# A change to a kernel

A Trainium2 kernel in Tile for eight cores. Each change is traced through the code before it is run; then its result is given, and at the end why.

## The inputs

From the reference program:

~~~python
D_MODEL = 1024
BATCH = 1
SEQ = 512
DEPTH = 1
HEAD_DIM = 64
N_FOX_HEADS = 8
N_SB_HEADS = 8
FOX_WIDTH = N_FOX_HEADS * HEAD_DIM
SB_WIDTH = N_SB_HEADS * HEAD_DIM
IN_COLS = 3 * FOX_WIDTH + N_FOX_HEADS + 3 * SB_WIDTH + 2 * D_MODEL
D_FF = 2816
CONV_WIDTH = 3
Q_BLOCK = 128
LN_EPS = 1e-5
N_MOD = 6
DEEPNORM_ALPHA = (2.0 * DEPTH) ** 0.25
DEEPNORM_BETA = (8.0 * DEPTH) ** -0.25
ATTN_SCALE = HEAD_DIM ** -0.5
kernel_name = "fox_stickbreak_gated_hybrid_deepnorm_adaln"
_drawn_inputs = setup_float32
def setup_float32(seed: int = 0) -> dict:
    key = jax.random.key(0)
    ks = jax.random.split(key, 17)
    f32 = jnp.float32
    d = D_MODEL
    nrm = lambda k, shape, s: jax.random.normal(k, shape, f32) * s
    return {
        "x": nrm(ks[0], (BATCH, SEQ, d), 1.0),
        "c": nrm(ks[1], (BATCH, d), 1.0),
        "w_ada": nrm(ks[2], (d, N_MOD * d), 0.1 * d ** -0.5),
        "b_ada": nrm(ks[3], (N_MOD * d,), 0.01),
        "w_in": nrm(ks[4], (d, IN_COLS), d ** -0.5),
        "b_forget": jnp.linspace(1.0, 5.0, N_FOX_HEADS, dtype=f32) + nrm(ks[5], (N_FOX_HEADS,), 0.1),
        "w_fox_proj": nrm(ks[6], (FOX_WIDTH, d), FOX_WIDTH ** -0.5),
        "w_sb_proj": nrm(ks[7], (SB_WIDTH, d), SB_WIDTH ** -0.5),
        "w_o": nrm(ks[8], (d, d), DEEPNORM_BETA * d ** -0.5),
        "ln1_g": 1.0 + nrm(ks[9], (d,), 0.02),
        "ln1_b": nrm(ks[10], (d,), 0.02),
        "w_up": nrm(ks[11], (d, 2 * D_FF), d ** -0.5),
        "conv_w": nrm(ks[12], (CONV_WIDTH, 2 * D_FF), CONV_WIDTH ** -0.5),
        "conv_b": nrm(ks[13], (2 * D_FF,), 0.01),
        "w_down": nrm(ks[14], (D_FF, d), DEEPNORM_BETA * D_FF ** -0.5),
        "ln2_g": 1.0 + nrm(ks[15], (d,), 0.02),
        "ln2_b": nrm(ks[16], (d,), 0.02),
    }
def setup_float32(seed=0):
    import zlib
    import numpy as np
    out = dict(_drawn_inputs(seed))
    spreads = {}
    factors = {'b_ada': 6.635,
     'ln1_g': 2.728,
     'ln1_b': 2.798,
     'conv_b': 8.0,
     'ln2_g': 2.859,
     'ln2_b': 2.858}
    for name, (base, spread) in spreads.items():
        noise = np.random.default_rng([zlib.crc32(name.encode()), seed]).standard_normal(out[name].shape)
        drawn = base * np.exp(spread * noise) if base else spread * noise
        out[name] = __import__('jax').numpy.asarray(drawn.astype(out[name].dtype))
    for name, factor in factors.items():
        out[name] = (out[name] * factor).astype(out[name].dtype)
    return out
def setup_inputs():
    return {k: jnp.asarray(v).astype(jnp.bfloat16) for k, v in setup_float32(0).items()}
~~~

## The kernel

This version passes the check below.

~~~python
import concourse.bass as bass
import concourse.tile as tile
from concourse import mybir
BF = mybir.dt.bfloat16
F32 = mybir.dt.float32
A = mybir.AluOpType
AF = mybir.ActivationFunctionType
X = mybir.AxisListType.X
G = [list(range(8))]
ALPHA = 2.0 ** 0.25
EPS = 1e-5
BIG = 1e30
KT = [(0, 128), (128, 128), (256, 96)]
def input_shard_spec():
    return {}
def kernel(tc, ins, outs):
    nc = tc.nc
    with (
        tc.sbuf_pool(name="sb", bufs=1) as pool,
        tc.psum_pool(name="ps", bufs=8) as pp,
        tc.tile_pool(name="dr", bufs=1, space=bass.MemoryType.DRAM) as dpool,
        tc.manual_schedule(),
    ):
        body(tc, nc, ins, outs, pool, pp, dpool)
def body(tc, nc, ins, outs, pool, pp, dpool):
    x, w_ada, w_in, w_up = ins["x"], ins["w_ada"], ins["w_in"], ins["w_up"]
    def T(shape, dt, name, tag=None):
        return pool.tile(shape, dt, name=name, tag=tag or name)
    def P(name, dt=F32, shape=(128, 512)):
        return pp.tile(list(shape), dt, tag="ps", name=name)
    def block(outs_, n):
        return tc.collective(replica_groups=G, shared_outs=outs_, sems=n)
    def gather(dst, src, pat):
        with block([dst], 1) as cc:
            inc = cc.remote_dma_broadcast_einops(dst, src, remote_sem=cc.sems[0], repeat=pat)
            cc.wait_inc(cc.sems[0], inc, acquire=[dst])
    pid = nc.partition_id()
    sp, act, pl, ve, te = nc.sync, nc.scalar, nc.gpsimd, nc.vector, nc.tensor
    DEP = mybir.DependencyInfo(mybir.DependencyClass.Sync, mybir.DependencyReason.DATA)
    dmas = []
    def late(out, in_, back=4):
        i = sp.dma_start(out=out, in_=in_)
        if len(dmas) >= back:
            tc.add_manual_dep(i.ins, dmas[-back].ins.name, DEP, reason="load window")
        dmas.append(i)
        return i
    c1 = T([128, 1], BF, "c1")
    act.dma_start(out=c1[:], in_=ins["c"][0, bass.ds(pid * 128, 128)].unsqueeze(1))
    wada = T([128, 2048], BF, "wada")
    sp.dma_start(out=wada[:], in_=w_ada[bass.ds(pid * 128, 128), 0:2048])
    b16 = T([16, 128], BF, "b16")
    act.dma_start(out=b16[:], in_=ins["b_ada"][0:2048].rearrange("(k p) -> k p", p=128))
    xt = T([128, 4, 1024], BF, "xt", "b0")
    for t in range(4):
        (sp if t < 2 else act).dma_start(out=xt[:, t, :], in_=x[0, t * 128:(t + 1) * 128, :])
    nc.scalar.preload_act_table_set("sigmoid_and_others")
    wqk = T([128, 8, 4, 64], BF, "wqk")
    wvf = T([128, 8, 129], BF, "wvf")
    wg = T([128, 8, 256], BF, "wg")
    def wsl(off, n, mul):
        return w_in[:, bass.ds(pid * mul + off, n)].rearrange("(k p) c -> p k c", p=128)
    ident = T([128, 128], BF, "ident")
    pl.memset(ident[:], 0.0)
    pl.affine_select(ident[:], ident[:], [[-1, 128]], A.not_equal, 1.0, 0, 1)
    ones = T([128, 512], BF, "ones")
    ve.memset(ones[:], 1.0)
    epst = T([128, 1], F32, "epst")
    ve.memset(epst[:], EPS)
    id8 = T([16, 16], BF, "id8")
    ve.tensor_scalar(id8[:], ident[0:16, 0:16], 0.125, None, op0=A.mult)
    crow = T([8, 128], BF, "crow")
    pl.dma_start(out=crow[:], in_=ins["c"][0, :].rearrange("(k p) -> k p", p=128))
    cwr = T([8, 352], BF, "cwr")
    for j in range(2):
        pl.dma_start(out=cwr[4 * j:4 * j + 3, :], in_=ins["conv_w"][:, bass.ds(pid * 352 + 2816 * j, 352)])
        pl.dma_start(out=cwr[4 * j + 3:4 * j + 4, :], in_=ins["conv_b"][bass.ds(pid * 352 + 2816 * j, 352)].unsqueeze(0))
    bfor = T([1, 1], BF, "bfor")
    pl.dma_start(out=bfor[:], in_=ins["b_forget"][bass.ds(pid, 1)].unsqueeze(0))
    brow = T([4, 128], BF, "brow")
    pl.dma_start(out=brow[:], in_=ins["b_ada"][bass.ds(pid * 512 + 2048, 512)].rearrange("(k p) -> k p", p=128))
    mfox = T([128, 128], BF, "mfox")
    pl.memset(mfox[:], 0.0)
    pl.affine_select(mfox[:], mfox[:], [[-1, 128]], A.is_ge, BIG, 0, 1)
    msb = T([128, 128], BF, "msb")
    pl.memset(msb[:], 0.0)
    pl.affine_select(msb[:], msb[:], [[-1, 128]], A.is_gt, BIG, 0, 1)
    pair = T([128, 4, 32], F32, "pair")
    npair = T([128, 4, 32], F32, "npair")
    for a in range(4):
        s = slice(32 * a, 32 * a + 32)
        ve.tensor_scalar(pair[s], ident[s, s].unsqueeze(1).to_broadcast([32, 4, 32]), 1.0 / 1024, None, op0=A.mult)
    ve.tensor_scalar(npair[:], pair[:], -1.0, None, op0=A.mult)
    sel2 = T([4, 2, 64], BF, "sel2")
    for jj in range(2):
        for h2 in range(2):
            ve.tensor_copy(sel2[:, jj, 32 * h2:32 * h2 + 32], ident[0:4, 2 * h2 + jj:2 * h2 + jj + 1].to_broadcast([4, 32]))
    tsel = T([128, 2, 32], BF, "tsel")
    t16 = T([128, 16], F32, "t16")
    ve.tensor_reduce(t16[:], ident[:].rearrange("p (r q) -> p q r", q=16), axis=X, op=A.add)
    for j in range(2):
        ve.tensor_copy(tsel[:, j, j::2], t16[:])
        ve.memset(tsel[:, j, 1 - j::2], 0.0)
    TtA = T([128, 387], F32, "TtA")
    TtB = [T([128, 385], F32, "TtB0"), T([128, 513], F32, "TtB1")]
    for tl, col in ((TtA, 128), (TtA, 385), (TtB[0], 384), (TtB[1], 512)):
        ve.memset(tl[:, col:col + 1], 1.0)
    def busy(ps, n):
        for w in range(n):
            te.matmul(ps[:], lhsT=ident[:], rhs=ones[:], start=True, stop=True)
    warm = P("warm")
    busy(warm, 10)
    mps = P("mps")
    te.matmul(mps[:, 0:16], lhsT=b16[:], rhs=id8[:], start=True, stop=False)
    for j in range(16):
        te.matmul(mps[:, j:j + 1], lhsT=wada[:, j * 128:(j + 1) * 128], rhs=c1[:], start=False, stop=(j == 15))
    mcol = T([128, 16], F32, "mcol")
    mc = ve.tensor_copy(mcol[:], mps[:, 0:16])
    md = T([128, 8, 16], F32, "md")
    gather(md[:], mcol[:], "R p f -> S p R f")
    wdma = []
    for n, (dst, src) in enumerate((
            (wqk[:, :, 0, :], wsl(0, 64, 64)), (wqk[:, :, 1, :], wsl(1544, 64, 64)),
            (wqk[:, :, 2, :], wsl(512, 64, 64)), (wqk[:, :, 3, :], wsl(2056, 64, 64)),
            (wvf[:, :, 128:129], wsl(1536, 1, 1)))):
        i = sp.dma_start(out=dst, in_=src)
        wdma.append(i)
    late(wvf[:, :, 0:64], wsl(1024, 64, 64))
    late(wvf[:, :, 64:128], wsl(2568, 64, 64))
    for j in range(2):
        late(wg[:, 4 * j:4 * j + 4, :], wsl(3080, 256, 256)[:, 4 * j:4 * j + 4, :])
    U0 = T([128, 512], BF, "U0")
    pl.memset(U0[:], 1.0)
    pl.affine_select(U0[:], U0[:], [[1, 512]], A.is_ge, 0.0, 0, -1)
    sel = T([4, 128], BF, "sel")
    pl.memset(sel[:], 1.0)
    pl.affine_select(sel[:], sel[:], [[1, 128]], A.is_ge, 0.0, 0, -32)
    pl.affine_select(sel[:], sel[:], [[-1, 128]], A.is_ge, 0.0, 31, 32)
    hb = [T([128, 2, 514], BF, f"hb{t}") for t in range(3)]
    for t in range(3):
        pl.memset(hb[t][:, :, 0:2], 0.0)
    wadr = T([128, 8, 512], BF, "wadr", "b3")
    wadr_src = w_ada[:, bass.ds(pid * 512 + 2048, 512)].rearrange("(k p) c -> p k c", p=128)
    for j in range(4):
        late(wadr[:, 2 * j:2 * j + 2, :], wadr_src[:, 2 * j:2 * j + 2, :])
    wp = T([128, 2, 4, 1024], BF, "wp")
    for j in range(2):
        for b, nm in enumerate(("w_fox_proj", "w_sb_proj")):
            late(wp[64 * j:64 * j + 64, b], ins[nm][256 * j:256 * j + 256, :].rearrange("(q a) c -> q a c", a=4))
    xo = T([128, 2, 256], BF, "xo")
    xos = x[0, :, :].rearrange("(g q) c -> q g c", g=2)[bass.ds(pid * 32, 32)]
    for h in range(4):
        pl.dma_start(out=xo[32 * h:32 * h + 32], in_=xos[:, :, 256 * h:256 * h + 256])
    gR = T([4, 4, 256], BF, "gR")
    for m, nm in enumerate(("ln1_g", "ln1_b", "ln2_g", "ln2_b")):
        pl.dma_start(out=gR[:, m, :], in_=ins[nm][:].rearrange("(h c) -> h c", h=4))
    uT = T([128, 8, 512], BF, "uT", "b2")
    xps = [P("xps", BF, [128, 1024]) for kk in range(4)]
    for t in range(4):
        for k in range(8):
            o = (k % 2) * 512 + t * 128
            i = te.transpose(xps[k // 2][:, o:o + 128], xt[:, t, k * 128:k * 128 + 128], ident[:])
        if t == 2:
            xtr = i
    tc.add_manual_dep(wdma[1].ins, mc.ins.name, DEP, reason="exchange first")
    tc.add_manual_dep(wdma[2].ins, xtr.ins.name, DEP, reason="exchange first")
    cps = P("cps", BF, [128, 1024])
    te.transpose(cps[:, 0:8], crow[:], ident[0:8, 0:8])
    for t, (o, m) in enumerate(KT):
        te.transpose(cps[0:m, 8 + t * 8:16 + t * 8], cwr[:, o:o + m], ident[0:8, 0:8])
    cT = T([128, 8], BF, "cT")
    cwc = T([128, 3, 8], F32, "cwc")
    act.copy(cT[:], cps[:, 0:8])
    act.copy(cwc[:, 0:2, :], cps[:, 8:24].rearrange("p (a b) -> p a b", a=2))
    act.copy(cwc[0:96, 2, :], cps[0:96, 24:32])
    pq, pk = P("pq"), P("pk")
    busy(pq, 4)
    ms = T([128, 16], F32, "ms")
    ve.tensor_reduce(ms[:], md[:].rearrange("p r f -> p f r"), axis=X, op=A.add)
    ve.tensor_scalar(ms[:, 8:16], ms[:, 8:16], 1.0, None, op0=A.add)
    for k in (0, 2, 1, 3, 4, 5, 7, 6):
        src = xps[k // 2][:, (k % 2) * 512:(k % 2) * 512 + 512]
        if k in (2, 3, 7):
            act.activation(uT[:, k, :], src, AF.Identity, bias=ms[:, k:k + 1], scale=ms[:, 8 + k:9 + k])
        else:
            ve.tensor_scalar(uT[:, k, :], src, ms[:, 8 + k:9 + k], ms[:, k:k + 1], op0=A.mult, op1=A.add)
    ks = (0, 2, 1, 3, 4, 5, 7, 6)
    cnt = [0, 0]
    for w in (0, 0, 0, 0, 1, 1, 0, 1, 1, 0, 1, 0, 1, 0, 1, 1):
        n = cnt[w]
        cnt[w] += 1
        k = ks[n]
        te.matmul((pq, pk)[w][:], lhsT=wqk[:, k, 2 * w:2 * w + 2, :].rearrange("p a b -> p (a b)"), rhs=uT[:, k, :], start=(n == 0), stop=(n == 7))
    Q = T([128, 512], BF, "Q")
    K = T([128, 512], BF, "K")
    for a in range(2):
        act.activation(Q[:, 256 * a:256 * a + 256], pq[:, 256 * a:256 * a + 256], AF.Copy, scale=-0.125)
        ve.tensor_copy(K[:, 256 * a:256 * a + 256], pk[:, 256 * a:256 * a + 256])
    az = T([128, 4], F32, "az")
    lf = T([128, 4], F32, "lf")
    lhi = T([128, 4], BF, "lhi")
    llo = T([128, 4], BF, "llo")
    cumB = T([128, 512], F32, "cumB")
    gps = {}
    zA = P("zA")
    zB = [P("zB0"), P("zB1")]
    offA = [(0, 0, 128), (1, 128, 256)]
    def zmm(ps, o, i, half, mask):
        n = 128 * (i + 1)
        hs = slice(64 * half, 64 * half + 64)
        te.matmul(ps[:, o:o + n], lhsT=Q[hs, 128 * i:n], rhs=K[hs, 0:n], start=True, stop=False)
        te.matmul(ps[:, o + 128 * i:o + n], lhsT=ident[:], rhs=mask[:], start=False, stop=True)
    omA = T([128, 384], F32, "omA")
    omB = [T([128, 384], F32, "omB0"), T([128, 512], F32, "omB1")]
    zmm(zA, 0, 0, 1, msb)
    zmm(zA, 128, 1, 1, msb)
    act.activation(omA[:], zA[:, 0:384], AF.Sigmoid)
    zmm(zB[0], 0, 2, 1, msb)
    act.activation(omB[0][:], zB[0][:, 0:384], AF.Sigmoid)
    zmm(zB[1], 0, 3, 1, msb)
    act.activation(omB[1][:], zB[1][:], AF.Sigmoid)
    fps_ = P("fps_")
    te.matmul(fps_[:, 0:4], lhsT=ones[0:1, 0:128], rhs=bfor[:].to_broadcast([1, 4]), start=True, stop=False)
    for n, k in enumerate(ks):
        for t in range(4):
            te.matmul(fps_[:, t:t + 1], lhsT=uT[:, k, t * 128:t * 128 + 128], rhs=wvf[:, k, 128:129], start=False, stop=(n == 7 and t == 3))
    nc.scalar.preload_act_table_set("natural_log_exp_and_others")
    act.activation(az[:], fps_[:, 0:4], AF.Abs)
    act.activation(az[:], az[:], AF.Exp, scale=-1.0)
    act.activation(az[:], az[:], AF.Ln, bias=1.0)
    sA = P("sA")
    zmm(sA, 0, 0, 0, mfox)
    zmm(sA, 128, 1, 0, mfox)
    sB = [P("sB0"), P("sB1")]
    zmm(sB[0], 0, 2, 0, mfox)
    zmm(sB[1], 0, 3, 0, mfox)
    def scan(Tt, o, om, oo, n):
        ve.tensor_tensor_scan(Tt[:, o:o + n][:, ::-1], om[:, oo:oo + n][:, ::-1], ones[:, 0:n], 1.0, op0=A.mult, op1=A.mult)
    scan(TtA, 0, omA, 0, 128)
    scan(TtA, 129, omA, 128, 256)
    aA = T([128, 385], BF, "aA")
    ve.tensor_tensor(aA[:], TtA[:, 1:386], TtA[:, 0:385], op=A.subtract)
    scan(TtB[0], 0, omB[0], 0, 384)
    th = T([128, 2, 512], F32, "th", "wada")
    sg = T([128, 2, 512], BF, "sg")
    vS = T([128, 4, 128], BF, "vS")
    ys = T([128, 512], BF, "ys")
    mn = [T([128, 1], F32, f"mn{i}") for i in range(4)]
    rs = [T([128, 1], F32, f"rs{i}") for i in range(4)]
    LA = T([128, 384], F32, "LA")
    peA = T([128, 384], BF, "peA")
    pnA = T([128, 384], BF, "pnA")
    L = [T([128, 384], F32, "LB0"), T([128, 512], F32, "LB1")]
    pe_ = [T([128, 384], BF, "peB0"), T([128, 512], BF, "peB1")]
    pn = [T([128, 384], BF, "pnB0"), T([128, 512], BF, "pnB1")]
    aB = [T([128, 384], BF, "aB0"), T([128, 512], BF, "aB1")]
    aTA = T([128, 384], BF, "aTA")
    pTA = T([128, 384], BF, "pTA")
    rcol = T([128, 4], BF, "rcol")
    mrow = T([4, 128], BF, "mrow")
    dg = T([128, 3, 2, 3, 128], BF, "dg", "wqk")
    Y = [T([128, 2, 4, 32], BF, f"Y{g}") for g in range(2)]
    gt = T([128, 4, 8, 32], BF, "gt")
    mdr = T([4, 8, 128], BF, "mdr")
    mT = [T([128, 8, 32], BF, f"mT{g}") for g in range(2)]
    aoffs = {(0, 0): 0, (1, 0): 129, (1, 1): 257}
    blocks0 = [(0, 0), (1, 0), (1, 1)]
    vps = {}
    def v_mm(t):
        if t % 2 == 0:
            vps[t // 2] = P("vps")
        ps = vps[t // 2]
        for k in range(8):
            te.matmul(ps[:, t % 2 * 128:t % 2 * 128 + 128], lhsT=uT[:, k, 128 * t:128 * t + 128], rhs=wvf[:, k, 0:128], start=(k == 0), stop=(k == 7))
    def v_ev(h):
        act.copy(vS[:, 2 * h:2 * h + 2, :].rearrange("p a b -> p (a b)"), vps[h][:, 0:256])
    def fox(q):
        src, dst, pe, o, n = ((sA, LA, peA, 0, 128), (sA, LA, peA, 128, 256), (sB[0], L[0], pe_[0], 0, 384), (sB[1], L[1], pe_[1], 0, 512))[q]
        ve.tensor_tensor_reduce(dst[:, o:o + n], src[:, o:o + n], cumB[:, 0:n], 1.0, 3e38, A.add, A.min, mn[q][:])
        return lambda: act.activation(pe[:, o:o + n], dst[:, o:o + n], AF.Exp, bias=mn[q][:], scale=-1.0, accum_out=rs[q][:])
    def norm(q):
        pe, dst, o, n = ((peA, pnA, 0, 128), (peA, pnA, 128, 256), (pe_[0], pn[0], 0, 384), (pe_[1], pn[1], 0, 512))[q]
        ve.reciprocal(rs[q][:], rs[q][:])
        ve.tensor_scalar(dst[:, o:o + n], pe[:, o:o + n], rs[q][:], None, op0=A.mult)
    aT, pT = {}, {}
    def tr_sb(q):
        ta = P("tas", BF, [128, 1024])
        n = 128 * (3 + q)
        for j in range(3 + q):
            te.transpose(ta[:, 128 * j:128 * j + 128], aB[q][:, 128 * j:128 * j + 128], ident[:])
        aT[q] = T([128, 512], BF, f"aTB{q}")
        return lambda: act.copy(aT[q][:, 0:n], ta[:, 0:n])
    def tr_fox(q):
        ta = P("taf", BF, [128, 1024])
        n = 128 * (3 + q)
        for j in range(3 + q):
            te.transpose(ta[:, 128 * j:128 * j + 128], pn[q][:, 128 * j:128 * j + 128], ident[:])
        pT[q] = T([128, 512], BF, f"pTB{q}")
        (act.copy if q == 0 else ve.tensor_copy)(pT[q][:, 0:n], ta[:, 0:n])
    tA = P("tA", BF, [128, 1024])
    for n, b in enumerate(blocks0):
        te.transpose(tA[:, 128 * n:128 * n + 128], aA[:, aoffs[b]:aoffs[b] + 128], ident[:])
    act.copy(aTA[:], tA[:, 0:384])
    ve.tensor_tensor(aB[0][:], TtB[0][:, 1:385], TtB[0][:, 0:384], op=A.subtract)
    ve.scalar_tensor_tensor(lf[:], fps_[:, 0:4], 0.0, az[:], op0=A.min, op1=A.subtract)
    ve.tensor_copy(lhi[:], lf[:])
    ve.tensor_tensor(llo[:], lf[:], lhi[:], op=A.subtract)
    v_mm(0)
    tr_sb(0)()
    cb = P("cb")
    for j in range(4):
        te.matmul(cb[:, 128 * j:512], lhsT=lhi[:, j:j + 1].to_broadcast([128, 128]), rhs=U0[:, 0:512 - 128 * j], start=(j == 0), stop=False)
        te.matmul(cb[:, 128 * j:512], lhsT=llo[:, j:j + 1].to_broadcast([128, 128]), rhs=U0[:, 0:512 - 128 * j], start=False, stop=(j == 3))
    act.copy(cumB[:], cb[:])
    scan(TtB[1], 0, omB[1], 0, 512)
    ve.tensor_tensor(aB[1][:], TtB[1][:, 1:513], TtB[1][:, 0:512], op=A.subtract)
    v_mm(1)
    v_ev(0)
    fox(0)()
    fox(1)()
    e_sb1 = tr_sb(1)
    v_mm(2)
    v_mm(3)
    fox(2)()
    norm(0)
    norm(1)
    e3 = fox(3)
    rps = P("rps")
    te.matmul(rps[:, 0:4], lhsT=brow[:], rhs=ident[0:4, 0:4], start=True, stop=False)
    for j in range(4):
        for k in range(8):
            te.matmul(rps[:, j:j + 1], lhsT=wadr[:, k, 128 * j:128 * j + 128], rhs=cT[:, k:k + 1], start=False, stop=(j == 3 and k == 7))
    tA2 = P("tA2", BF, [128, 1024])
    for n in range(3):
        te.transpose(tA2[:, 128 * n:128 * n + 128], pnA[:, 128 * n:128 * n + 128], ident[:])
    act.copy(pTA[:], tA2[:, 0:384])
    act.copy(rcol[:], rps[:, 0:4])
    yA = P("yA")
    for n, (i, j) in enumerate(blocks0):
        te.matmul(yA[64:128, 128 * i:128 * i + 128], lhsT=vS[:, j, 64:128], rhs=aTA[:, 128 * n:128 * n + 128], start=(j == 0), stop=(j == i))
    for n, (i, j) in enumerate(blocks0):
        te.matmul(yA[0:64, 128 * i:128 * i + 128], lhsT=vS[:, j, 0:64], rhs=pTA[:, 128 * n:128 * n + 128], start=(j == 0), stop=(j == i))
    te.transpose(tA2[0:4, 512:640], rcol[:], ident[:])
    e3()
    act.copy(ys[:, 0:256], yA[:, 0:256])
    act.copy(mrow[:], tA2[0:4, 512:640])
    e_sb1()
    v_ev(1)
    norm(2)
    norm(3)
    with block([Y[0][:], mdr[:], gt[:], Y[1][:]], 4) as cc:
        def send_y(i, g):
            src = ys[:, 256 * g:256 * g + 256].rearrange("p (S t) -> p S t", S=8)
            inc = 0
            for b in range(2):
                inc += cc.remote_dma_broadcast_einops(Y[g][:, b], src[64 * b:64 * b + 64], remote_sem=cc.sems[i], rearrange="R (f a) S t -> S (R f) a t", sizes={"a": 4})
            return lambda: cc.wait_inc(cc.sems[i], inc, acquire=[Y[g][:]])
        def send(i, dst, src, **kw):
            inc = cc.remote_dma_broadcast_einops(dst, src, remote_sem=cc.sems[i], **kw)
            return lambda: cc.wait_inc(cc.sems[i], inc, acquire=[dst])
        wait_y0 = send_y(0, 0)
        wait_md = send(1, mdr[:], mrow[:], repeat="R p f -> S p R f")
        def gate_mm(j, ks):
            if j not in gps:
                gps[j] = P("gps")
            for k in ks:
                te.matmul(gps[j][:], lhsT=wg[:, k, 128 * j:128 * j + 128], rhs=uT[:, k, :], start=(k == 0), stop=(k == 7))
        def gate_act(j):
            act.activation(th[:, j, :], gps[j][:], AF.Tanh, scale=0.5)
            ve.tensor_scalar(sg[:, j, :], th[:, j, :], 1.0, None, op0=A.add)
        def attn_y(q):
            i = 2 + q
            for j in range(i + 1):
                te.matmul(yB[0:64, 128 * q:128 * q + 128], lhsT=vS[:, j, 0:64], rhs=pT[q][:, 128 * j:128 * j + 128], start=(j == 0), stop=(j == i))
            for j in range(i + 1):
                te.matmul(yB[64:128, 128 * q:128 * q + 128], lhsT=vS[:, j, 64:128], rhs=aT[q][:, 128 * j:128 * j + 128], start=(j == 0), stop=(j == i))
        mg = {}
        def merged_mm(g):
            fp, bp = P("fp"), P("bp")
            mg[g] = fp, bp
            for a in range(2):
                for r2 in range(4):
                    pos, c = a * 4 + r2, 2 * r2 + a
                    for b, ps in enumerate((fp, bp)):
                        for r in range(4):
                            te.matmul(ps[:, pos * 32:pos * 32 + 32], lhsT=wp[:, b, r, c * 128:c * 128 + 128], rhs=Y[g][:, b, r, :], start=(r == 0), stop=(r == 3))
        def merged_ve(g):
            fp, bp = mg[g]
            t1 = T([128, 256], F32, f"t1{g}")
            t2 = T([128, 256], F32, f"t2{g}")
            gv = gt[:].rearrange("p (a g) r t -> p g a (r t)", g=2)
            def v3(ap):
                return ap.rearrange("p (a q) -> p a q", a=2)
            ve.tensor_tensor(v3(t1[:]), v3(fp[:, 0:256]), gv[:, g, :, 0:128], op=A.mult)
            ve.tensor_tensor(v3(t2[:]), v3(bp[:, 0:256]), gv[:, g, :, 128:256], op=A.mult)
            ve.tensor_tensor(mT[g][:].rearrange("p c t -> p (c t)"), t1[:], t2[:], op=A.add)
        gate_mm(0, range(4))
        tr_fox(0)
        tr_fox(1)
        gate_mm(0, range(4, 8))
        nc.scalar.preload_act_table_set("silu_and_others")
        gate_act(0)
        gate_mm(1, range(8))
        yB = P("yB")
        attn_y(0)
        attn_y(1)
        gate_act(1)
        act.copy(ys[:, 256:512], yB[:, 0:256])
        wait_gt = send(2, gt[:], sg[:].rearrange("p a (g S t) -> p (a g) S t", g=2, S=8), rearrange="R p b S t -> S p b R t")
        wait_y1 = send_y(3, 1)
        wait_y0()
        wait_md()
        wait_gt()
        wait_y1()
        xa = T([128, 2, 256], F32, "xa")
        gN = T([128, 4, 256], F32, "gN")
        G1h = T([128, 256], F32, "G1h")
        G2p = T([128, 256], F32, "G2p")
        sc2p = T([128, 256], F32, "sc2p")
        sh2 = T([128, 256], F32, "sh2")
        A1 = T([128, 256], F32, "A1")
        B1 = T([128, 256], F32, "B1")
        ag1 = T([128, 256], F32, "ag1")
        ab1 = T([128, 256], F32, "ab1")
        def dgs(ts):
            for t in ts:
                o, m = KT[t]
                for j in range(2):
                    for tap in range(3):
                        ve.tensor_scalar(dg[0:m, t, j, tap, 0:m], ident[0:m, 0:m], cwc[0:m, t, 4 * j + tap:4 * j + tap + 1], None, op0=A.mult)
        nc.scalar.preload_act_table_set("natural_log_exp_and_others")
        merged_mm(0)
        merged_mm(1)
        gmp = [P("gmp0"), P("gmp1")]
        for q in range(2):
            for hf in range(2):
                for jj in range(2):
                    te.matmul(gmp[q][64 * hf:64 * hf + 64, :].rearrange("p (m j c) -> p m j c", m=2, j=2)[:, :, jj, :], lhsT=sel2[:, jj, :],
                              rhs=mdr[:, 4 * q + hf:4 * q + hf + 3:2, :], start=True, stop=True)
        act.activation(xa[:].rearrange("p a b -> p (a b)"), xo[:].rearrange("p a b -> p (a b)"), AF.Copy, scale=ALPHA)
        act.activation(G1h[:], gmp[0][:, 0:256], AF.Copy, scale=0.5, bias=0.5)
        act.activation(sc2p[:], gmp[1][:, 0:256], AF.Copy, bias=1.0)
        act.activation(G2p[:], gmp[1][:, 256:512], AF.Copy, bias=1.0)
        act.copy(sh2[:], gmp[0][:, 256:512])
        dgs((1,))
        merged_ve(0)
        merged_ve(1)
    wo = T([128, 8, 1024], BF, "wo")
    wo_src = ins["w_o"][:, :].rearrange("(k p) c -> p k c", p=128)
    for j in range(8):
        late(wo[:, j:j + 1, :], wo_src[:, j:j + 1, :])
    wup = T([128, 8, 2, 352], BF, "wup")
    wdn = T([128, 3, 1024], BF, "wdn")
    for kh in range(4):
        for j in range(2):
            late(wup[:, 2 * kh:2 * kh + 2, j, :], w_up[256 * kh:256 * kh + 256, bass.ds(pid * 352 + 2816 * j, 352)].rearrange("(k p) c -> p k c", p=128))
    late(wdn[:, 0, :], ins["w_down"][bass.ds(pid * 352, 128), :])
    late(wdn[:, 1, :], ins["w_down"][bass.ds(pid * 352 + 128, 128), :])
    late(wdn[0:96, 2, :], ins["w_down"][bass.ds(pid * 352 + 256, 96), :])
    def wo_mm(g):
        ao = P("ao")
        for pos in range(8):
            c = 2 * (pos % 4) + pos // 4
            for h in range(4):
                te.matmul(ao[32 * h:32 * h + 32, 0:256], lhsT=mT[g][:, pos, :], rhs=wo[:, c, 256 * h:256 * h + 256], start=(pos == 0), stop=(pos == 7))
        return ao
    class Norm:
        def __init__(self, src, gate, res, nm):
            self.src, self.gate, self.res, self.nm = src, gate, res, nm
            self.r = T([128, 256], F32, "r" + nm)
            self.st = T([128, 2], F32, "st" + nm)
            self.s2 = T([128, 3], F32, "s2" + nm)
            self.nv = T([128, 1], F32, "nv" + nm)
        def a(self):
            sq = T([128, 256], BF, "sq" + self.nm)
            r, st = self.r, self.st
            ve.tensor_tensor(r[:], self.src, self.gate, op=A.mult)
            ve.scalar_tensor_tensor(r[:], r[:], 1.0, self.res, op0=A.mult, op1=A.add, accum_out=st[:, 0:1])
            ve.scalar_tensor_tensor(sq[:], r[:], 1.0, r[:], op0=A.mult, op1=A.mult, accum_out=st[:, 1:2])
        def b(self):
            s2, nv = self.s2, self.nv
            lp = P("lnp")
            te.matmul(lp[:, 0:2], lhsT=pair[:].rearrange("p a b -> p (a b)"), rhs=self.st[:], start=True, stop=True)
            te.matmul(lp[:, 2:3], lhsT=npair[:].rearrange("p a b -> p (a b)"), rhs=self.st[:, 0:1], start=True, stop=True)
            ve.tensor_copy(s2[:], lp[:, 0:3])
            ve.scalar_tensor_tensor(nv[:], s2[:, 0:1], s2[:, 2:3], s2[:, 1:2], op0=A.mult, op1=A.add)
            act.activation(nv[:], nv[:], AF.Ln, bias=epst[:])
            act.activation(nv[:], nv[:], AF.Exp, scale=-0.5)
        def affine(self, out, g_, b_, nm):
            tmp = T([128, 256], F32, "tm" + nm)
            ve.scalar_tensor_tensor(tmp[:], self.r[:], self.s2[:, 0:1], g_, op0=A.subtract, op1=A.mult)
            ve.scalar_tensor_tensor(out, tmp[:], self.nv[:], b_, op0=A.mult, op1=A.add)
    U2_ = T([128, 2, 8, 256], BF, "U2", "b3")
    U2 = [U2_[:, g] for g in range(2)]
    xa2 = [T([128, 256], F32, f"xa2{g}") for g in range(2)]
    u2 = [T([128, 256], BF, f"u2{g}") for g in range(2)]
    u2t = [T([128, 256], BF, f"u2t{g}") for g in range(2)]
    actT = T([128, 3, 512], BF, "actT")
    ups = {}
    def u2_tr(g):
        tps = P("u2p", BF, [128, 1024])
        for j in range(2):
            te.transpose(tps[:, 128 * j:128 * j + 128], u2[g][:, 128 * j:128 * j + 128], ident[:])
        ve.tensor_copy(u2t[g][:], tps[:, 0:256])
    def up_mm(g, t):
        o, m = KT[t]
        ps = ups[g, t] = up0 if (g, t) == (0, 0) else P("up")
        for j in range(2):
            for kt in range(8):
                h4, jj = kt // 2, kt % 2
                te.matmul(ps[0:m, 256 * j:256 * j + 256], lhsT=wup[:, kt, j, o:o + m], rhs=U2[g][:, :, jj * 128 + h4 * 32:jj * 128 + h4 * 32 + 32], start=(kt == 0), stop=(kt == 7))
        act.copy(hb[t][0:m, :, 2 + 256 * g:258 + 256 * g], ps[0:m, :].rearrange("p (j n) -> p j n", j=2))
    def conv_ve(g, t):
        o, m = KT[t]
        cv = T([128, 2, 256], F32, f"cv{t}{g}")
        for j in range(2):
            w = cwc[0:m, t, 4 * j:4 * j + 4]
            act.activation(cv[0:m, j, :], ups[g, t][0:m, 256 * j:256 * j + 256], AF.Identity, bias=w[:, 3:4], scale=w[:, 2:3])
            for tap in (1, 0):
                ve.scalar_tensor_tensor(cv[0:m, j, :], hb[t][0:m, j, 256 * g + tap:256 * g + tap + 256], w[:, tap:tap + 1], cv[0:m, j, :], op0=A.mult, op1=A.add)
        sl = T([128, 256], BF, f"sl{t}{g}")
        act.activation(sl[0:m, :], cv[0:m, 0, :], AF.Silu)
        ve.tensor_tensor(actT[0:m, t, 256 * g:256 * g + 256], cv[0:m, 1, :], sl[0:m, :], op=A.mult)
    def conv_pe(g, t):
        o, m = KT[t]
        cv = P("cv")
        for j in range(2):
            for tap in range(3):
                te.matmul(cv[0:m, 256 * j:256 * j + 256], lhsT=dg[0:m, t, j, tap, 0:m], rhs=hb[t][0:m, j, 256 * g + tap:256 * g + tap + 256], start=(tap == 0), stop=(tap == 2))
        sl = T([128, 256], BF, f"slp{t}")
        act.activation(sl[0:m, :], cv[0:m, 0:256], AF.Silu, bias=cwc[0:m, t, 3:4])
        ve.scalar_tensor_tensor(actT[0:m, t, 256 * g:256 * g + 256], cv[0:m, 256:512], cwc[0:m, t, 7:8], sl[0:m, :], op0=A.add, op1=A.mult)
    def lncoef(q):
        lnp = P("lnq")
        te.matmul(lnp[:], lhsT=sel[:], rhs=gR[:, 2 * q:2 * q + 2, :].rearrange("p a b -> p (a b)"), start=True, stop=True)
        act.copy(gN[:, 2 * q:2 * q + 2, :].rearrange("p a b -> p (a b)"), lnp[:])
    ao0 = wo_mm(0)
    lncoef(0)
    act.activation(ag1[:], gN[:, 0, :], AF.Copy, scale=ALPHA)
    act.activation(ab1[:], gN[:, 1, :], AF.Copy, scale=ALPHA)
    ao1 = wo_mm(1)
    lncoef(1)
    n0 = Norm(ao0[:, 0:256], G1h[:], xa[:, 0, :], "10")
    n0.a()
    ve.tensor_tensor(A1[:], gN[:, 0, :], sc2p[:], op=A.mult)
    ve.tensor_tensor(B1[:], gN[:, 1, :], sc2p[:], op=A.mult)
    ve.tensor_tensor(B1[:], B1[:], sh2[:], op=A.add)
    n0.b()
    n0.affine(u2[0][:], A1[:], B1[:], "u")
    with block([U2[0], U2[1]], 2) as cc:
        up0 = P("up")
        busy(up0, 4)
        u2_tr(0)
        busy(up0, 5)
        i0 = cc.remote_dma_broadcast_einops(U2[0], u2t[0][:], remote_sem=cc.sems[0], repeat="R p f -> S p R f")
        n1 = Norm(ao1[:, 0:256], G1h[:], xa[:, 1, :], "11")
        n1.a()
        n1.b()
        n1.affine(u2[1][:], A1[:], B1[:], "u")
        cc.wait_inc(cc.sems[0], i0, acquire=[U2[0]])
        nc.scalar.preload_act_table_set("silu_and_others")
        up_mm(0, 0)
        u2_tr(1)
        i1 = cc.remote_dma_broadcast_einops(U2[1], u2t[1][:], remote_sem=cc.sems[1], repeat="R p f -> S p R f")
        n0.affine(xa2[0][:], ag1[:], ab1[:], "x")
        n1.affine(xa2[1][:], ag1[:], ab1[:], "x")
        cc.wait_inc(cc.sems[1], i1, acquire=[U2[1]])
    conv_ve(0, 0)
    dgs((2,))
    for t in range(1, 3):
        up_mm(0, t)
        conv_ve(0, t)
    for t in range(3):
        up_mm(1, t)
    rcv = T([128, 2, 2, 2, 512], BF, "rcv", "b1")
    part_ = T([128, 2, 2, 2, 512], BF, "part", "b2")
    oall_ = T([128, 2, 8, 256], BF, "oall", "b0")
    oall = [oall_[:, g] for g in range(2)]
    with block([rcv[:], oall_[:]], 6) as cc:
        incs = [0, 0]
        def down(g, h):
            part = part_[:, g, h]
            av = actT[:, :, 256 * g:256 * g + 256].rearrange("p k (m u) -> p k u m", u=2)
            for tt in range(2):
                ps = P("dn")
                for t, (o, m) in enumerate(KT):
                    te.matmul(ps[:], lhsT=av[0:m, t, tt], rhs=wdn[0:m, t, 512 * h:512 * h + 512], start=(t == 0), stop=(t == 2))
                if tt == 0:
                    act.copy(part[:, tt, :], ps[:])
                else:
                    ve.tensor_copy(part[:, tt, :], ps[:])
            incs[g] += cc.remote_dma_broadcast_einops(rcv[:, g, h], part, remote_sem=cc.sems[g], rearrange="R (S q) j c -> S (R q) j c")
        def tail(g):
            fo = P("fo")
            for h in range(2):
                for j in range(2):
                    for hh in range(2):
                        h4 = 2 * h + hh
                        te.matmul(fo[32 * h4:32 * h4 + 32, 0:256], lhsT=tsel[:, j, :], rhs=rcv[:, g, h, j, 256 * hh:256 * hh + 256], start=(j == 0), stop=(j == 1))
            nn = Norm(fo[:, 0:256], G2p[:], xa2[g][:], f"2{g}")
            nn.a()
            nn.b()
            ob = T([128, 256], BF, f"ob{g}")
            nn.affine(ob[:], gN[:, 2, :], gN[:, 3, :], "o")
            ws = []
            for hh in range(2):
                ps = slice(64 * hh, 64 * hh + 64)
                i = cc.remote_dma_broadcast_einops(oall_[ps, g], ob[ps, :], remote_sem=cc.sems[2 + 2 * g + hh], repeat="R p f -> S p R f")
                ws.append((cc.sems[2 + 2 * g + hh], i, oall_[ps, g]))
            return ws
        def store(g, ws):
            for hh, (sem, i, dst) in enumerate(ws):
                cc.wait_inc(sem, i, acquire=[dst])
                for h in (2 * hh, 2 * hh + 1):
                    (act if g == 1 and h % 2 else sp).dma_start(
                        out=outs[0][0, 256 * g:256 * g + 256, 256 * h:256 * h + 256].rearrange("(r t) c -> t r c", t=32),
                        in_=oall[g][32 * h:32 * h + 32])
        down(0, 0)
        conv_ve(1, 0)
        conv_pe(1, 1)
        conv_pe(1, 2)
        down(0, 1)
        nc.scalar.preload_act_table_set("natural_log_exp_and_others")
        down(1, 0)
        down(1, 1)
        cc.wait_inc(cc.sems[0], incs[0], acquire=[rcv[:, 0]])
        w0 = tail(0)
        cc.wait_inc(cc.sems[1], incs[1], acquire=[rcv[:, 1]])
        w1 = tail(1)
        store(0, w0)
        store(1, w1)
~~~

## The check

Each version is built for the chip and then run in the instruction-level simulator with its race detector on. The run must end, and the outputs must be finite and agree with the reference within bounds. A version can fail by a data race, a semaphore race, a deadlock, NaN or inf, wrong values, a read of memory that it has not written, or a refusal by the build. The simulator fills memory that was never written with NaN and refuses most reads of bytes that still belong to an earlier tile. Tile gives a tile its slot at its first write; tiles of one tag take their slots in the order in which the code first writes them, while other ready work may be reordered; a deadlock over slots is found when the kernel is built.

## Change 1, to the kernel above

~~~diff
--- before.py
+++ after.py
@@ -1,3 +1,4 @@
+from contextlib import ExitStack
 import concourse.bass as bass
 import concourse.tile as tile
 from concourse import mybir
@@ -30,10 +31,6 @@
         return pp.tile(list(shape), dt, tag="ps", name=name)
     def block(outs_, n):
         return tc.collective(replica_groups=G, shared_outs=outs_, sems=n)
-    def gather(dst, src, pat):
-        with block([dst], 1) as cc:
-            inc = cc.remote_dma_broadcast_einops(dst, src, remote_sem=cc.sems[0], repeat=pat)
-            cc.wait_inc(cc.sems[0], inc, acquire=[dst])
     pid = nc.partition_id()
     sp, act, pl, ve, te = nc.sync, nc.scalar, nc.gpsimd, nc.vector, nc.tensor
     DEP = mybir.DependencyInfo(mybir.DependencyClass.Sync, mybir.DependencyReason.DATA)
@@ -59,6 +56,9 @@
     wg = T([128, 8, 256], BF, "wg")
     def wsl(off, n, mul):
         return w_in[:, bass.ds(pid * mul + off, n)].rearrange("(k p) c -> p k c", p=128)
+    md = T([128, 8, 16], F32, "md")
+    first = ExitStack()
+    cc = first.enter_context(block([md[:]], 1))
     ident = T([128, 128], BF, "ident")
     pl.memset(ident[:], 0.0)
     pl.affine_select(ident[:], ident[:], [[-1, 128]], A.not_equal, 1.0, 0, 1)
@@ -115,8 +115,8 @@
         te.matmul(mps[:, j:j + 1], lhsT=wada[:, j * 128:(j + 1) * 128], rhs=c1[:], start=False, stop=(j == 15))
     mcol = T([128, 16], F32, "mcol")
     mc = ve.tensor_copy(mcol[:], mps[:, 0:16])
-    md = T([128, 8, 16], F32, "md")
-    gather(md[:], mcol[:], "R p f -> S p R f")
+    cc.wait_inc(cc.sems[0], cc.remote_dma_broadcast_einops(md[:], mcol[:], remote_sem=cc.sems[0], repeat="R p f -> S p R f"), acquire=[md[:]])
+    first.close()
     wdma = []
     for n, (dst, src) in enumerate((
             (wqk[:, :, 0, :], wsl(0, 64, 64)), (wqk[:, :, 1, :], wsl(1544, 64, 64)),
@@ -158,11 +158,8 @@
     for t in range(4):
         for k in range(8):
             o = (k % 2) * 512 + t * 128
-            i = te.transpose(xps[k // 2][:, o:o + 128], xt[:, t, k * 128:k * 128 + 128], ident[:])
-        if t == 2:
-            xtr = i
+            te.transpose(xps[k // 2][:, o:o + 128], xt[:, t, k * 128:k * 128 + 128], ident[:])
     tc.add_manual_dep(wdma[1].ins, mc.ins.name, DEP, reason="exchange first")
-    tc.add_manual_dep(wdma[2].ins, xtr.ins.name, DEP, reason="exchange first")
     cps = P("cps", BF, [128, 1024])
     te.transpose(cps[:, 0:8], crow[:], ident[0:8, 0:8])
     for t, (o, m) in enumerate(KT):
@@ -201,6 +198,17 @@
     llo = T([128, 4], BF, "llo")
     cumB = T([128, 512], F32, "cumB")
     gps = {}
+    vS = T([128, 4, 128], BF, "vS")
+    vps = {}
+    def v_mm(t):
+        if t % 2 == 0:
+            vps[t // 2] = P("vps")
+        ps = vps[t // 2]
+        for k in range(8):
+            te.matmul(ps[:, t % 2 * 128:t % 2 * 128 + 128], lhsT=uT[:, k, 128 * t:128 * t + 128], rhs=wvf[:, k, 0:128], start=(k == 0), stop=(k == 7))
+    def v_ev(h):
+        act.copy(vS[:, 2 * h:2 * h + 2, :].rearrange("p a b -> p (a b)"), vps[h][:, 0:256])
+    v_mm(0)
     zA = P("zA")
     zB = [P("zB0"), P("zB1")]
     offA = [(0, 0, 128), (1, 128, 256)]
@@ -218,6 +226,8 @@
     act.activation(omB[0][:], zB[0][:, 0:384], AF.Sigmoid)
     zmm(zB[1], 0, 3, 1, msb)
     act.activation(omB[1][:], zB[1][:], AF.Sigmoid)
+    v_mm(1)
+    v_ev(0)
     fps_ = P("fps_")
     te.matmul(fps_[:, 0:4], lhsT=ones[0:1, 0:128], rhs=bfor[:].to_broadcast([1, 4]), start=True, stop=False)
     for n, k in enumerate(ks):
@@ -227,12 +237,8 @@
     act.activation(az[:], fps_[:, 0:4], AF.Abs)
     act.activation(az[:], az[:], AF.Exp, scale=-1.0)
     act.activation(az[:], az[:], AF.Ln, bias=1.0)
-    sA = P("sA")
-    zmm(sA, 0, 0, 0, mfox)
-    zmm(sA, 128, 1, 0, mfox)
-    sB = [P("sB0"), P("sB1")]
-    zmm(sB[0], 0, 2, 0, mfox)
-    zmm(sB[1], 0, 3, 0, mfox)
+    v_mm(2)
+    v_mm(3)
     def scan(Tt, o, om, oo, n):
         ve.tensor_tensor_scan(Tt[:, o:o + n][:, ::-1], om[:, oo:oo + n][:, ::-1], ones[:, 0:n], 1.0, op0=A.mult, op1=A.mult)
     scan(TtA, 0, omA, 0, 128)
@@ -242,7 +248,6 @@
     scan(TtB[0], 0, omB[0], 0, 384)
     th = T([128, 2, 512], F32, "th", "wada")
     sg = T([128, 2, 512], BF, "sg")
-    vS = T([128, 4, 128], BF, "vS")
     ys = T([128, 512], BF, "ys")
     mn = [T([128, 1], F32, f"mn{i}") for i in range(4)]
     rs = [T([128, 1], F32, f"rs{i}") for i in range(4)]
@@ -264,15 +269,6 @@
     mT = [T([128, 8, 32], BF, f"mT{g}") for g in range(2)]
     aoffs = {(0, 0): 0, (1, 0): 129, (1, 1): 257}
     blocks0 = [(0, 0), (1, 0), (1, 1)]
-    vps = {}
-    def v_mm(t):
-        if t % 2 == 0:
-            vps[t // 2] = P("vps")
-        ps = vps[t // 2]
-        for k in range(8):
-            te.matmul(ps[:, t % 2 * 128:t % 2 * 128 + 128], lhsT=uT[:, k, 128 * t:128 * t + 128], rhs=wvf[:, k, 0:128], start=(k == 0), stop=(k == 7))
-    def v_ev(h):
-        act.copy(vS[:, 2 * h:2 * h + 2, :].rearrange("p a b -> p (a b)"), vps[h][:, 0:256])
     def fox(q):
         src, dst, pe, o, n = ((sA, LA, peA, 0, 128), (sA, LA, peA, 128, 256), (sB[0], L[0], pe_[0], 0, 384), (sB[1], L[1], pe_[1], 0, 512))[q]
         ve.tensor_tensor_reduce(dst[:, o:o + n], src[:, o:o + n], cumB[:, 0:n], 1.0, 3e38, A.add, A.min, mn[q][:])
@@ -300,53 +296,63 @@
     for n, b in enumerate(blocks0):
         te.transpose(tA[:, 128 * n:128 * n + 128], aA[:, aoffs[b]:aoffs[b] + 128], ident[:])
     act.copy(aTA[:], tA[:, 0:384])
+    v_ev(1)
     ve.tensor_tensor(aB[0][:], TtB[0][:, 1:385], TtB[0][:, 0:384], op=A.subtract)
     ve.scalar_tensor_tensor(lf[:], fps_[:, 0:4], 0.0, az[:], op0=A.min, op1=A.subtract)
     ve.tensor_copy(lhi[:], lf[:])
     ve.tensor_tensor(llo[:], lf[:], lhi[:], op=A.subtract)
-    v_mm(0)
-    tr_sb(0)()
+    scan(TtB[1], 0, omB[1], 0, 512)
+    ve.tensor_tensor(aB[1][:], TtB[1][:, 1:513], TtB[1][:, 0:512], op=A.subtract)
+    sA = P("sA")
+    zmm(sA, 0, 0, 0, mfox)
+    zmm(sA, 128, 1, 0, mfox)
     cb = P("cb")
     for j in range(4):
         te.matmul(cb[:, 128 * j:512], lhsT=lhi[:, j:j + 1].to_broadcast([128, 128]), rhs=U0[:, 0:512 - 128 * j], start=(j == 0), stop=False)
         te.matmul(cb[:, 128 * j:512], lhsT=llo[:, j:j + 1].to_broadcast([128, 128]), rhs=U0[:, 0:512 - 128 * j], start=False, stop=(j == 3))
     act.copy(cumB[:], cb[:])
-    scan(TtB[1], 0, omB[1], 0, 512)
-    ve.tensor_tensor(aB[1][:], TtB[1][:, 1:513], TtB[1][:, 0:512], op=A.subtract)
-    v_mm(1)
-    v_ev(0)
+    sB = [P("sB0"), P("sB1")]
+    zmm(sB[0], 0, 2, 0, mfox)
+    zmm(sB[1], 0, 3, 0, mfox)
     fox(0)()
     fox(1)()
-    e_sb1 = tr_sb(1)
-    v_mm(2)
-    v_mm(3)
+    tr_sb(0)()
     fox(2)()
+    tr_sb(1)()
+    def gate_mm(j, ks):
+        if j not in gps:
+            gps[j] = P("gps")
+        for k in ks:
+            te.matmul(gps[j][:], lhsT=wg[:, k, 128 * j:128 * j + 128], rhs=uT[:, k, :], start=(k == 0), stop=(k == 7))
+    def gate_act(j):
+        act.activation(th[:, j, :], gps[j][:], AF.Tanh, scale=0.5)
+        ve.tensor_scalar(sg[:, j, :], th[:, j, :], 1.0, None, op0=A.add)
+    gate_mm(0, range(8))
     norm(0)
     norm(1)
-    e3 = fox(3)
+    fox(3)()
+    tA2 = P("tA2", BF, [128, 1024])
+    for n in range(3):
+        te.transpose(tA2[:, 128 * n:128 * n + 128], pnA[:, 128 * n:128 * n + 128], ident[:])
+    act.copy(pTA[:], tA2[:, 0:384])
+    nc.scalar.preload_act_table_set("silu_and_others")
+    norm(2)
+    norm(3)
     rps = P("rps")
     te.matmul(rps[:, 0:4], lhsT=brow[:], rhs=ident[0:4, 0:4], start=True, stop=False)
     for j in range(4):
         for k in range(8):
             te.matmul(rps[:, j:j + 1], lhsT=wadr[:, k, 128 * j:128 * j + 128], rhs=cT[:, k:k + 1], start=False, stop=(j == 3 and k == 7))
-    tA2 = P("tA2", BF, [128, 1024])
-    for n in range(3):
-        te.transpose(tA2[:, 128 * n:128 * n + 128], pnA[:, 128 * n:128 * n + 128], ident[:])
-    act.copy(pTA[:], tA2[:, 0:384])
-    act.copy(rcol[:], rps[:, 0:4])
     yA = P("yA")
     for n, (i, j) in enumerate(blocks0):
         te.matmul(yA[64:128, 128 * i:128 * i + 128], lhsT=vS[:, j, 64:128], rhs=aTA[:, 128 * n:128 * n + 128], start=(j == 0), stop=(j == i))
     for n, (i, j) in enumerate(blocks0):
         te.matmul(yA[0:64, 128 * i:128 * i + 128], lhsT=vS[:, j, 0:64], rhs=pTA[:, 128 * n:128 * n + 128], start=(j == 0), stop=(j == i))
+    act.copy(rcol[:], rps[:, 0:4])
     te.transpose(tA2[0:4, 512:640], rcol[:], ident[:])
-    e3()
     act.copy(ys[:, 0:256], yA[:, 0:256])
+    gate_act(0)
     act.copy(mrow[:], tA2[0:4, 512:640])
-    e_sb1()
-    v_ev(1)
-    norm(2)
-    norm(3)
     with block([Y[0][:], mdr[:], gt[:], Y[1][:]], 4) as cc:
         def send_y(i, g):
             src = ys[:, 256 * g:256 * g + 256].rearrange("p (S t) -> p S t", S=8)
@@ -359,14 +365,6 @@
             return lambda: cc.wait_inc(cc.sems[i], inc, acquire=[dst])
         wait_y0 = send_y(0, 0)
         wait_md = send(1, mdr[:], mrow[:], repeat="R p f -> S p R f")
-        def gate_mm(j, ks):
-            if j not in gps:
-                gps[j] = P("gps")
-            for k in ks:
-                te.matmul(gps[j][:], lhsT=wg[:, k, 128 * j:128 * j + 128], rhs=uT[:, k, :], start=(k == 0), stop=(k == 7))
-        def gate_act(j):
-            act.activation(th[:, j, :], gps[j][:], AF.Tanh, scale=0.5)
-            ve.tensor_scalar(sg[:, j, :], th[:, j, :], 1.0, None, op0=A.add)
         def attn_y(q):
             i = 2 + q
             for j in range(i + 1):
@@ -393,12 +391,8 @@
             ve.tensor_tensor(v3(t1[:]), v3(fp[:, 0:256]), gv[:, g, :, 0:128], op=A.mult)
             ve.tensor_tensor(v3(t2[:]), v3(bp[:, 0:256]), gv[:, g, :, 128:256], op=A.mult)
             ve.tensor_tensor(mT[g][:].rearrange("p c t -> p (c t)"), t1[:], t2[:], op=A.add)
-        gate_mm(0, range(4))
         tr_fox(0)
         tr_fox(1)
-        gate_mm(0, range(4, 8))
-        nc.scalar.preload_act_table_set("silu_and_others")
-        gate_act(0)
         gate_mm(1, range(8))
         yB = P("yB")
         attn_y(0)
@@ -538,13 +532,13 @@
     act.activation(ag1[:], gN[:, 0, :], AF.Copy, scale=ALPHA)
     act.activation(ab1[:], gN[:, 1, :], AF.Copy, scale=ALPHA)
     ao1 = wo_mm(1)
-    lncoef(1)
     n0 = Norm(ao0[:, 0:256], G1h[:], xa[:, 0, :], "10")
     n0.a()
     ve.tensor_tensor(A1[:], gN[:, 0, :], sc2p[:], op=A.mult)
     ve.tensor_tensor(B1[:], gN[:, 1, :], sc2p[:], op=A.mult)
     ve.tensor_tensor(B1[:], B1[:], sh2[:], op=A.add)
     n0.b()
+    lncoef(1)
     n0.affine(u2[0][:], A1[:], B1[:], "u")
     with block([U2[0], U2[1]], 2) as cc:
         up0 = P("up")
@@ -575,21 +569,24 @@
     part_ = T([128, 2, 2, 2, 512], BF, "part", "b2")
     oall_ = T([128, 2, 8, 256], BF, "oall", "b0")
     oall = [oall_[:, g] for g in range(2)]
-    with block([rcv[:], oall_[:]], 6) as cc:
+    with block([rcv[:], oall_[:]], 8) as cc:
         incs = [0, 0]
-        def down(g, h):
+        def down(g, h, tt, ev):
             part = part_[:, g, h]
             av = actT[:, :, 256 * g:256 * g + 256].rearrange("p k (m u) -> p k u m", u=2)
-            for tt in range(2):
-                ps = P("dn")
-                for t, (o, m) in enumerate(KT):
-                    te.matmul(ps[:], lhsT=av[0:m, t, tt], rhs=wdn[0:m, t, 512 * h:512 * h + 512], start=(t == 0), stop=(t == 2))
-                if tt == 0:
-                    act.copy(part[:, tt, :], ps[:])
-                else:
-                    ve.tensor_copy(part[:, tt, :], ps[:])
-            incs[g] += cc.remote_dma_broadcast_einops(rcv[:, g, h], part, remote_sem=cc.sems[g], rearrange="R (S q) j c -> S (R q) j c")
-        def tail(g):
+            ps = P("dn")
+            for t, (o, m) in enumerate(KT):
+                te.matmul(ps[:], lhsT=av[0:m, t, tt], rhs=wdn[0:m, t, 512 * h:512 * h + 512], start=(t == 0), stop=(t == 2))
+            if ev == "a":
+                act.copy(part[:, tt, :], ps[:])
+            elif ev == "v":
+                ve.tensor_copy(part[:, tt, :], ps[:])
+            else:
+                act.copy(part[:, tt, 0:256], ps[:, 0:256])
+                ve.tensor_copy(part[:, tt, 256:512], ps[:, 256:512])
+            if tt:
+                incs[g] += cc.remote_dma_broadcast_einops(rcv[:, g, h], part, remote_sem=cc.sems[g], rearrange="R (S q) j c -> S (R q) j c")
+        def total(g):
             fo = P("fo")
             for h in range(2):
                 for j in range(2):
@@ -598,33 +595,41 @@
                         te.matmul(fo[32 * h4:32 * h4 + 32, 0:256], lhsT=tsel[:, j, :], rhs=rcv[:, g, h, j, 256 * hh:256 * hh + 256], start=(j == 0), stop=(j == 1))
             nn = Norm(fo[:, 0:256], G2p[:], xa2[g][:], f"2{g}")
             nn.a()
+            return nn
+        def finish(g, nn):
             nn.b()
             ob = T([128, 256], BF, f"ob{g}")
             nn.affine(ob[:], gN[:, 2, :], gN[:, 3, :], "o")
             ws = []
-            for hh in range(2):
-                ps = slice(64 * hh, 64 * hh + 64)
-                i = cc.remote_dma_broadcast_einops(oall_[ps, g], ob[ps, :], remote_sem=cc.sems[2 + 2 * g + hh], repeat="R p f -> S p R f")
-                ws.append((cc.sems[2 + 2 * g + hh], i, oall_[ps, g]))
+            for h in range(0, 4, 2 - g):
+                ps = slice(32 * h, 32 * (h + 2 - g))
+                sem = cc.sems[2 + h + g * 2]
+                i = cc.remote_dma_broadcast_einops(oall_[ps, g], ob[ps, :], remote_sem=sem, repeat="R p f -> S p R f")
+                ws.append((sem, i, oall_[ps, g], range(h, h + 2 - g)))
             return ws
         def store(g, ws):
-            for hh, (sem, i, dst) in enumerate(ws):
+            for sem, i, dst, hs in ws:
                 cc.wait_inc(sem, i, acquire=[dst])
-                for h in (2 * hh, 2 * hh + 1):
+                for h in hs:
                     (act if g == 1 and h % 2 else sp).dma_start(
                         out=outs[0][0, 256 * g:256 * g + 256, 256 * h:256 * h + 256].rearrange("(r t) c -> t r c", t=32),
                         in_=oall[g][32 * h:32 * h + 32])
-        down(0, 0)
+        down(0, 0, 0, "a")
+        down(0, 0, 1, "a")
         conv_ve(1, 0)
         conv_pe(1, 1)
+        down(0, 1, 0, "a")
         conv_pe(1, 2)
-        down(0, 1)
+        down(0, 1, 1, "a")
         nc.scalar.preload_act_table_set("natural_log_exp_and_others")
-        down(1, 0)
-        down(1, 1)
+        down(1, 0, 0, "a")
+        down(1, 0, 1, "a")
         cc.wait_inc(cc.sems[0], incs[0], acquire=[rcv[:, 0]])
-        w0 = tail(0)
+        t0 = total(0)
+        down(1, 1, 0, "a")
+        down(1, 1, 1, "av")
+        w0 = finish(0, t0)
         cc.wait_inc(cc.sems[1], incs[1], acquire=[rcv[:, 1]])
-        w1 = tail(1)
+        w1 = finish(1, total(1))
         store(0, w0)
         store(1, w1)
~~~

### Trace

1. Hunks in diff order.
 - `ExitStack` is imported and `gather` removed.
 - `md` and its one-semaphore block are opened before `ident`; the send and wait stay after `mc`, then `first.close()`.
 - `xtr` and the manual dependency on `wdma[2]` go.
 - `vS`, `vps`, `v_mm`, `v_ev` move up. `v_mm(0)` precedes `zA`; `v_mm(1)` and `v_ev(0)` follow `omB[1]`; `v_mm(2)` and `v_mm(3)` follow `az`.
 - `sA`, `sB`, the second scan, `tr_sb`, `fox`, `norm`, `rps`, `tA2`, `yA` are reordered (tag "ps"). `gate_mm(0)` and `gate_act(0)` precede the second block.
 - `lncoef(1)` moves after `n0.b()`.
 - The last block takes 8 semaphores. `down` is split by `tt`, `tail` into `total` and `finish`; sends and stores of `oall_` get a new split and a new semaphore index.

2. Early block for `md`. Does anything reach `md` before the exchange? Its tag "md" is its own, so no earlier tile holds those bytes. Its only reader is `ve.tensor_reduce(ms[:], md[:]...)`, after `first.close()`. The wait `cc.wait_inc(cc.sems[0], ..., acquire=[md[:]])` comes before that read, and the source `mcol` is written by `mc` just above. What entering the block emits is not printed. Other blocks also hold compute and DMAs inside them. The name `cc` is rebound by later `with` lines only after the close.

3. Removed dependency. `wdma[2]` waited for `xtr`, a transpose of `xt`. It wrote `wqk[:, :, 2, :]`, which does not overlap `xt`, so only timing was held. The readers of `wqk` are matmuls, whose data dependence Tile tracks. The remaining dependency, `wdma[1]` on `mc`, points backward in the code.

4. Moved reads of V. `v_mm(0)` reads `uT` (written by the eight modulation lines) and `wvf[:, k, 0:128]` (the two `late` loads). Both writes precede it in the code. `vS[:, 0:2]` is written by `v_ev(0)` and `vS[:, 2:4]` by `v_ev(1)`; the first reader is the `yA` matmul, later than both. In one bank, `v_mm(0)` fills columns 0 to 127 with its whole group closed at k=7, and then `v_mm(1)` starts in 128 to 255. The second start clears bits but not data, as the Trainium skill says of PSUM, and the first group is already complete.

5. PSUM slots, 8 in all. First writes in order: warm 1, mps 2, xps 3–6, cps 7, pq 8, pk 9, vps0 10, zA 11, zB 12–13, fps_ 14, vps1 15, tA 16, sA 17, cb 18, sB 19–20, tas 21–22, gps0 23, tA2 24, rps 25, yA 26, taf 27–28, gps1 29, yB 30. Is the last reader of every tile n−8 written before tile n, which would be enough?
 - cb 18 against vps0: `v_ev(0)` is before it.
 - tas 22 against fps_: the `lf` line is before it.
 - gps0 23 against vps1: `v_ev(1)` is before it.
 - rps 25 against sA: `fox(1)` is before it.
 - taf 28 against sB1: `fox(3)` is before it.
 - fp 31 against gps0: `gate_act(0)` is before it.
 No such pair points forward.

6. The tail of the slots. ao0 37, lnq 38, ao1 39, lnp 40, lnq 41, up0 42, u2p 43, lnp 44, u2p 45, up 46–50, dn 51–52, cv 53, dn 54, cv 55, dn 56, dn 57–58, fo0 59, dn 60–61, lnp 62, fo1 63, lnp 64. up 50 against up0 42: last read in `conv_ve(0, 0)`, earlier. dn 56 against ups(1,0) 48: last read in `conv_ve(1, 0)`, earlier. fo0 59 is read in `nn.a()` and leaves before anything needs it. No slot cycle appears.

7. Attention operands. `fox(0)` reads `sA` and `cumB`; the `cb` copy precedes it. `tr_sb(1)` reads `aB[1]`, now written before `sA`. `tr_fox` reads `pn[q]`, written by `norm(2)` and `norm(3)`, which follow `fox(3)()`. `gate_act(0)` writes `th` in the slot of "wada", whose last reader is the `mps` loop. `mrow` follows the transpose of `rcol`. `n0.affine` needs only `A1`, `B1`, `s2`, `nv`, so `lncoef(1)` in between disturbs nothing; it writes `gN[:, 2:4]`, first read in the output affine.

8. `down`. For each (g, h), `tt` 0 then 1 write both halves of `part_[:, g, h]`, and `if tt:` sends after the second. For (1,1,1), "av" fills columns 0–255 on one engine and 256–511 on the other. Could the two evacuations meet in one bank at once? Both read the same PSUM tile, bank and quadrants; the Trainium skill's PSUM page says that simultaneous reads by two engines collide. Tile serialises same-bank pairs of different engines within a tensor, which closes this one. `incs[0]` is complete after (0,1,1), before its wait; `incs[1]` after (1,1,1), before its wait.

9. `finish`, the index `sem = cc.sems[2 + h + g * 2]`. For g=0, `range(0, 4, 2)` gives h = 0, 2:
 - h=0: rows 0–63, sem 2.
 - h=2: rows 64–127, sem 4.
 For g=1, `range(0, 4, 1)` gives h = 0, 1, 2, 3:
 - h=0: rows 0–31, sem 4.
 - h=1: sem 5; h=2: sem 6; h=3: sem 7.
 Eight semaphores cover the largest index, so nothing is out of range. But sem 3 is never used, and sem 4 serves both (g=0, h=2) and (g=1, h=0).

10. Is the sharing of sem 4 ordered? The code order is `w0 = finish(0, t0)`, the wait on sem 1, `w1 = finish(1, total(1))`, then `store(0, w0)`. So the send of g=1, h=0 is issued before `cc.wait_inc(sem, i, acquire=[dst])` for g=0, h=2. Both broadcasts raise sem 4 on each receiver while no wait on sem 4 lies between them. Could the wait on sem 1 separate them? It awaits only the `rcv[:, 1]` exchange, which leaves from `down` and says nothing about arrival of `oall_[64:128, 0]`. A faster peer can also send its g=1 part while a slower peer's g=0 part is outstanding.

11. Consequence. The first wait on sem 4 asks for the increments of one broadcast set. A mix from g=0 and g=1 can reach that count, and then `oall[0][64:128]` would be stored before all its rows had landed. The Trainium skill's DMA page describes this arithmetic: two DMAs in flight on one semaphore let a later one's completions fill an earlier wait. In `down`, sharing is harmless because a single wait asks for the summed `incs[g]`; here two separate waits each name a part. Whether `wait_inc` clears or counts onward is not printed; either way the first wait can be met by the other set. The former index gave 2, 3, 4, 5, all distinct.

12. Store loop bounds. `range(h, h + 2 - g)` gives {0,1}, {2,3} for g=0 and single values for g=1. Every output quarter is stored once, so shapes are sound.

13. Weighing. The rest of the reordering closes. Sem 4 is shared on every run, by two broadcasts that are outstanding before either wait, so a detector should report a semaphore race there. Early reading of `oall` is its possible effect on some schedules, and ranks below. The forecast is a semaphore race in the last block.

Verdict before the run: it fails with a semaphore race (chance of passing: 5 in 100).

### Result

The version failed with a semaphore race.

~~~text
concourse.bass_interp.WorkerRaceCondition: Worker process crashed during simulation: 1 (exit code 1), 3 (exit code 1), 6 (exit code 1), 7 (exit code 1), 8 (exit code 1)
Worker 1 raised bass_rust.SemaphoreRace: core 0 (I-1291) increments semaphore 104:collective_3_88 from 32 to 34 and is ordered neither after SP (I-2431)'s wait for it >= 32 nor after core 0 (I-1261) (incremented it to 18), core 7 (I-1261) (incremented it to 20), core 2 (I-1261) (incremented it to 22), core 5 (I-1261) (incremented it to 24), core 6 (I-1261) (incremented it to 26), core 3 (I-1261) (incremented it to 28), core 4 (I-1261) (incremented it to 30), core 1 (I-1261) (incremented it to 32), which that wait counted: on hardware it may land first and be what that wait saw instead.
(The other workers' errors are in this exception's `raised`, and on stderr.)
~~~

## Trying a fix

Steps 9 to 11 found it. Semaphore 104 is likely `cc.sems[4]`: I-1261 the (g=0, h=2) send, raising 16 to 32; I-1291 the (g=1, h=0) send, adding 2; I-2431 the wait in `store(0, w0)`. The earlier 16 is unexplained. Each send needs its own index.

~~~diff
--- before.py
+++ after.py
@@ -604,5 +604,5 @@
             for h in range(0, 4, 2 - g):
                 ps = slice(32 * h, 32 * (h + 2 - g))
-                sem = cc.sems[2 + h + g * 2]
+                sem = cc.sems[2 + h // (2 - g) + g * 2]
                 i = cc.remote_dma_broadcast_einops(oall_[ps, g], ob[ps, :], remote_sem=sem, repeat="R p f -> S p R f")
                 ws.append((sem, i, oall_[ps, g], range(h, h + 2 - g)))
~~~

For g=0 the index gives 2 and 3, for g=1 it gives 4, 5, 6 and 7: six different semaphores, apart from 0 and 1, within the block's eight. No later send can raise a count that an earlier store waits for. The patch adds no tile and no send. What remains is a second fault hidden by the first, in the reordered attention or the early block; the slot count and the data order speak against it. Chance of passing: 90 in 100.

The patched version passed the check.

The run confirms that distinct slots cure the fault; the patched version was not run on a chip. It keeps the rest of change 1 and adds no ordering: only the (g=0, h=2) send moves, from slot 4 to slot 3. It does not show which send each instruction number is, nor prove any other hunk alone. "Each send needs its own index" holds for these separately awaited sends: both `down` sends of one g safely share a slot.

## Why change 1 failed

The rule, from the message: a remote increment that a wait did not count must be ordered after that wait or after the increments it counted. Before the change, `2 + 2 * g + hh` kept the sets apart.

A chip can be harmed: a fast core's g=1 increment may stand in for a slow core's missing g=0 one, and the store reads unlanded rows. That corruption was not run here.

The trace in hindsight. The forecast was right, and step 9 decided it. Step 10 argues from where `cc.wait_inc` stands in the code, but that line only announces a count and holds no engine; the wait is carried by the SP store that reads the acquired rows, so moving the line alone would not order the g=1 send. Step 7's list of what `n0.affine` needs leaves out `r`, which `lncoef(1)` does not touch, so its conclusion stands. Step 11 left open whether `wait_inc` clears or counts onward: it clears nothing, for it only declares a gain that later accesses of the acquired rows wait for, and the message shows that wait as one for at least a count. Step 2 left open what entering the early block emits, since those lines are not printed; the patched version keeps that block and passes. The trace named no second fault.

To carry over. When a change alters how many pieces each group sends and computes the semaphore slot from loop indices, list the slot for every (group, piece) pair. Two broadcasts with separate waits need distinct slots unless the second's increments are ordered after the first wait or after the increments which that wait counts.
